# A change to a kernel

A Trainium2 kernel in Tile for eight cores. Each change is traced through the code before it is run; then its result is given, and at the end why.

## The inputs

From the reference program:

~~~python
D_MODEL = 1024
BATCH = 1
SEQ = 256
DEPTH = 2
CTX_LEN = 256
GRID_W = 64
BLOCK = 128
HEAD_DIM = 64
ROPE_THETA = 10000.0
EPS = 1e-6
ML_HEADS = 4
ML_DIM = 128
ML_WIDTH = ML_HEADS * ML_DIM
WIN_Q_HEADS = 8
WIN_KV_HEADS = 2
WINDOW = 128
WIN_WIDTH = WIN_Q_HEADS * HEAD_DIM
WIN_KV_WIDTH = WIN_KV_HEADS * HEAD_DIM
GLB_Q_HEADS = 8
GLB_KV_HEADS = 2
GLB_WIDTH = GLB_Q_HEADS * HEAD_DIM
GLB_KV_WIDTH = GLB_KV_HEADS * HEAD_DIM
N_BRANCH = 3
BRANCH_WIDTH = 512
D_FF = ((8 * D_MODEL + 3 * 256 - 1) // (3 * 256)) * 256
SPLITS = (ML_WIDTH, ML_WIDTH, ML_WIDTH, ML_WIDTH, 2 * ML_HEADS, 2 * ML_HEADS,
          WIN_WIDTH, WIN_KV_WIDTH, WIN_KV_WIDTH,
          GLB_WIDTH, GLB_KV_WIDTH, GLB_KV_WIDTH,
          N_BRANCH * D_MODEL)
D_IN = sum(SPLITS)
ML_F_OFF = 4 * ML_WIDTH + 2 * ML_HEADS
kernel_name = 'hybrid_mlstm_swa_axial_gqa_dit'
_drawn_inputs = setup_float32
def setup_float32(seed: int = 0) -> dict:
    key = jax.random.key(0)
    ks = jax.random.split(key, 24)
    f32 = jnp.float32
    def lin(k, shape, fan_in):
        return jax.random.normal(k, shape, f32) * fan_in ** -0.5
    def gain(k, shape):
        return 1.0 + 0.05 * jax.random.normal(k, shape, f32)
    b_in = 0.02 * jax.random.normal(ks[8], (DEPTH, D_IN), f32)
    f_bias = 3.0 + 3.0 * jax.random.uniform(ks[9], (DEPTH, 2 * ML_HEADS), f32)
    b_in = b_in.at[:, ML_F_OFF:ML_F_OFF + 2 * ML_HEADS].set(f_bias)
    return {
        'x': jax.random.normal(ks[0], (BATCH, SEQ, D_MODEL), f32),
        'c': jax.random.normal(ks[1], (BATCH, D_MODEL), f32),
        'ctx': jax.random.normal(ks[2], (BATCH, CTX_LEN, D_MODEL), f32),
        'c_ctx': jax.random.normal(ks[3], (D_MODEL,), f32),
        'w_mod': lin(ks[4], (DEPTH, D_MODEL, 6 * D_MODEL), D_MODEL),
        'b_mod': 0.02 * jax.random.normal(ks[5], (DEPTH, 6 * D_MODEL), f32),
        'norm1_g': gain(ks[6], (DEPTH, D_MODEL)),
        'w_in': lin(ks[7], (DEPTH, D_MODEL, D_IN), D_MODEL),
        'b_in': b_in,
        'ml_norm_g': gain(ks[10], (DEPTH, ML_HEADS, ML_DIM)),
        'win_sink': jax.random.normal(ks[11], (DEPTH, WIN_Q_HEADS), f32),
        'qn_g': gain(ks[12], (DEPTH, HEAD_DIM)),
        'kn_g': gain(ks[13], (DEPTH, HEAD_DIM)),
        'w_br': lin(ks[14], (DEPTH, N_BRANCH, BRANCH_WIDTH, D_MODEL), BRANCH_WIDTH),
        'w_o': lin(ks[15], (DEPTH, D_MODEL, D_MODEL), D_MODEL),
        'norm2_g': gain(ks[16], (DEPTH, D_MODEL)),
        'w_ff1': lin(ks[17], (DEPTH, D_MODEL, D_FF), D_MODEL),
        'w_ff3': lin(ks[18], (DEPTH, D_MODEL, D_FF), D_MODEL),
        'w_ff2': lin(ks[19], (DEPTH, D_FF, D_MODEL), D_FF),
        'final_g': gain(ks[20], (D_MODEL,)),
    }
def setup_float32(seed=0):
    import zlib
    import numpy as np
    out = dict(_drawn_inputs(seed))
    spreads = {}
    factors = {'ml_norm_g': 4.197, 'win_sink': 8.0, 'qn_g': 8.0, 'kn_g': 8.0}
    for name, (base, spread) in spreads.items():
        noise = np.random.default_rng([zlib.crc32(name.encode()), seed]).standard_normal(out[name].shape)
        drawn = base * np.exp(spread * noise) if base else spread * noise
        out[name] = jnp.asarray(drawn.astype(out[name].dtype))
    for name, factor in factors.items():
        out[name] = (out[name] * factor).astype(out[name].dtype)
    return out
def setup_inputs():
    return {k: jnp.asarray(v).astype(jnp.bfloat16) for k, v in setup_float32(0).items()}
~~~

## The kernel

This version passes the check below. Parts that the changes do not touch are left out, as marked.

~~~python
import numpy as np
import concourse.bass as bass
import concourse.tile as tile
from concourse import mybir
from concourse.kernels.custom_comms.mesh import (
    tile_mesh_allgather_device,
    tile_mesh_alltoall_device,
)
F32 = mybir.dt.float32
F16 = mybir.dt.float16
BF = mybir.dt.bfloat16
AF = mybir.ActivationFunctionType
OP = mybir.AluOpType
# ... lines 14 to 19 left out
CQ, CWQ, CK, CWK, CV, CWV, CIF, CO, CG, CW = 0, 128, 272, 400, 544, 672, 800, 816, 944, 1328
FT = [(0, 128), (128, 128), (256, 96)]
def input_shard_spec():
    return {
# ... lines 24 to 28 left out
        "w_mod": (None, ALL, None),
# ... lines 30 to 68 left out
def kernel(tc, ins, outs):
    nc = tc.nc
    with tc.manual_schedule(engines={mybir.EngineType.SP, mybir.EngineType.PE}):
        _body(tc, nc, ins, outs)
def _body(tc, nc, ins, outs):
    V, S, G, T, SY = nc.vector, nc.scalar, nc.gpsimd, nc.tensor, nc.sync
# ... lines 75 to 79 left out
    with ExitStack() as es:
        wp = es.enter_context(tc.sbuf_pool(name="wp", bufs=1))
        cp = es.enter_context(tc.sbuf_pool(name="cp", bufs=1))
# ... lines 83 to 88 left out
        def keep_warm(n):
            for _ in range(n):
                T.matmul(warm[:], idbf, t_cb[:, 0:512], start=True, stop=True)
        def act(out, in_, func, bias=None, scale=None, **kw):
# ... lines 93 to 97 left out
            return S.activation(out, in_, func, **a, **kw)
        LNEXP, TANH = "natural_log_exp_and_others", "exp_and_others"
        def order(later, first):
            tc.add_manual_dep(later.ins, first.ins.name, mybir.DependencyInfo(mybir.DependencyClass.NoSync, mybir.DependencyReason.DATA), reason="table set order")
        sets = dict(cur=None, ln=[], th=[])
        def use_ln():
            p = S.preload_act_table_set(LNEXP)
# ... lines 105 to 107 left out
        def use_tanh():
            p = S.preload_act_table_set(TANH)
# ... lines 110 to 112 left out
        def lnx(out, in_, func, **kw):
            i = act(out, in_, func, **kw)
            order(i, sets["cur"])
            sets["ln"].append(i)
            return i
        def tanh(out, in_, **kw):
            i = act(out, in_, AF.Tanh, **kw)
            order(i, sets["cur"])
            sets["th"].append(i)
            return i
        use_ln()
        pidv = V.partition_id()
        def chain(b, a):
            tc.add_manual_dep(b.ins, a.ins.name, mybir.DependencyInfo(mybir.DependencyClass.Sync, mybir.DependencyReason.DATA), reason="bulk load depth")
        xo = ap.tile([64, 1024], BF, name="xo", tag="a2ar")
        SY.dma_start(out=xo[0:32, :], in_=ins["ctx"].rearrange("o t d -> (o t) d"))
        SY.dma_start(out=xo[32:64, :], in_=ins["x"].rearrange("o t d -> (o t) d"))
        t_cb = cp.tile([128, 640], BF, name="t_cb")
        S.dma_start(out=t_cb[:], in_=nc.inline_tensor(cb_np.astype(bfa), name="cb")[:])
        crow = cp.tile([2, 128], BF, name="crow")
        G.dma_start(out=crow[0:1, :], in_=ins["c_ctx"].rearrange("(o k) -> o k", o=1))
        G.dma_start(out=crow[1:2, :], in_=ins["c"][:, :])
        t_c16 = cp.tile([128, 384], F16, name="t_c16")
        S.dma_start(out=t_c16[:], in_=nc.inline_tensor(c16_np, name="c16")[:])
        wm0 = ap.tile([128, 2048], BF, name="wm0", tag="a2as")
        bulk = [SY.dma_start(out=wm0[:], in_=ins["w_mod"][0][:, 0:2048])]
        pid = SY.partition_id()
# ... lines 140 to 145 stand in the diff
                chain(b, bulk[-depth[0]])
            bulk.append(b)
        rows = cp.tile([64, 128], BF, name="rows")
        V.memset(rows[:], 1.0)
        brow = cp.tile([96, 128], BF, name="brow")
        G.dma_start(out=rows[0:16, :], in_=ins["norm1_g"].rearrange("l (f p) -> (l f) p", p=128))
        G.dma_start(out=brow[:], in_=ins["b_mod"].rearrange("l (f p) -> (l f) p", p=128))
        G.dma_start(out=rows[16:32, :], in_=ins["norm2_g"].rearrange("l (f p) -> (l f) p", p=128))
        G.dma_start(out=rows[32:40, :], in_=ins["final_g"].rearrange("(f p) -> f p", p=128))
        G.dma_start(out=rows[40:42, 64:128], in_=ins["qn_g"][:, :])
        G.dma_start(out=rows[42:44, 64:128], in_=ins["kn_g"][:, :])
        binr = a1.tile([2, 3600], BF, name="binr", tag="yall1")
        bing = a1.tile([2, 3072], BF, name="bing", tag="yall0")
        G.dma_start(out=binr[:], in_=ins["b_in"][:, 0:3600])
        G.dma_start(out=bing[:], in_=ins["b_in"][:, 3600:6672])
        SY.dma_start(out=rows[44:46, :], in_=ins["ml_norm_g"][:, bass.ds(hd, 1), :].rearrange("l o e -> (l o) e"))
# ... lines 162 to 166 left out
        idbf, mwa, mwb, bdbf, onesbf = (t_cb[:, 128 * i:128 * i + 128] for i in range(5))
        idf, jf, trif, tritf, onesf = (t_cf[:, 128 * i:128 * i + 128] for i in range(5))
        win, wbr, wo, wf1, wf3, wf2 = [], [], [], [], [], []
        def load_win(l):
            w = wp.tile([128, 8, CW], BF, name=f"win{l}", tag="win", bufs=2)
            src = ins["w_in"][l].rearrange("(k p) n -> p k n", p=128)
            def pair(dst, base, off):
                for i in range(2):
                    bdma(w[:, :, dst + 64 * i:dst + 64 * i + 64], src[:, :, bass.ds(off + base + 768 * i, 64)])
            def one(dst, off):
                bdma(w[:, :, dst:dst + 128], src[:, :, bass.ds(off, 128)])
            one(CV, hd * 128 + 1024)
            bdma(w[:, :, CIF:CIF + 16], src[:, :, 2048:2064])
# ... lines 180 to 194 stand in the diff
            bdma(b[0:64, 4:12, :], ins["w_br"][l, 1].rearrange("(k p) n -> p k n", p=64))
            bdma(b[64:128, 4:12, :], ins["w_br"][l, 2].rearrange("(k p) n -> p k n", p=64))
            wbr.append(b)
            o = wp.tile([128, 1024], BF, name=f"wo{l}")
            bdma(o[:], ins["w_o"][l])
            wo.append(o)
        def load_ffn(l):
            f1 = wp.tile([128, 8, 352], BF, name=f"wf1{l}", tag="wf1")
            bdma(f1[:], ins["w_ff1"][l].rearrange("(k p) n -> p k n", p=128))
            wf1.append(f1)
            f3 = wp.tile([128, 8, 352], BF, name=f"wf3{l}", tag="wf3")
            bdma(f3[:], ins["w_ff3"][l].rearrange("(k p) n -> p k n", p=128))
            wf3.append(f3)
            f2 = wp.tile([128, 3, 1024], BF, name=f"wf2{l}", tag="wf2")
            bdma(f2[:, 0:2, :], ins["w_ff2"][l][0:256].rearrange("(k p) n -> p k n", p=128))
            bdma(f2[0:96, 2, :], ins["w_ff2"][l][256:352])
            wf2.append(f2)
        def load_rest(l):
# ... lines 213 to 224 stand in the diff
        V.memset(mhalf[:], -0.5)
        oneb = cp.tile([128, 1], F32, name="oneb")
        V.memset(oneb[:], 1.0)
        junk = ap.tile([64, 1024], BF, name="junk", tag="mW")
        ss0 = cp.tile([64, 1], F32, name="ss0")
        act(junk[:], xo[:], AF.Square, scale=1.0 / 32, accum_out=ss0[:])
        crp = pa.tile([128, 2], BF, name="crp", tag="pa")
        T.transpose(crp[:], crow[:], idbf[0:2, 0:2])
        ce = cp.tile([128, 2], F32, name="ce")
        lnx(ce[:], crp[:], AF.Exp, scale=-1.0)
        ce1 = cp.tile([128, 2], F32, name="ce1")
        V.tensor_scalar(ce1[:], ce[:], 1.0, None, OP.add)
        ce2 = cp.tile([128, 2], F32, name="ce2")
        V.reciprocal(ce2[:], ce1[:])
        cs = cp.tile([128, 2], F16, name="cs")
# ... lines 240 to 244 left out
        xn = ap.tile([64, 1024], F16, name="xn", tag="a2as")
        V.tensor_scalar(xn[:], xo[:], rs0[:], None, OP.mult)
        xnp = pa.tile([128, 8, 64], F16, name="xnp", tag="pa")
# ... lines 248 to 250 left out
        for s in (0, 1):
            xm = ap.tile([128, 256], F16, name="hmine", tag=f"hmine{s}")
            hmc = V.tensor_copy(xm[:].rearrange("p (f t) -> p f t", f=8), xnp[:, :, 32 * s:32 * s + 32])
            x_ = cp.tile([128, 8, 8, 32], F16, name=f"xg{s}", tag=f"hT{s}")
            tile_mesh_allgather_device(tc, x_[:].rearrange("p r f t -> p r (f t)"), xm[:], "R p f -> S p R f",
# ... lines 256 to 258 left out
        for l in range(2):
            mods.append(dict(md=cp.tile([128, 2, 48], F32, name=f"mod{l}"),
                             A=cp.tile([128, 2, 2, 8], F32, name=f"modA{l}"),
                             hg=cp.tile([128, 2, 8], F32, name=f"modhg{l}"),
                             hg2=cp.tile([128, 2, 8], F32, name=f"modhk{l}")))
        def modulation_a(parts, early):
            n = sum(t1 - t0 for _, t0, t1 in parts)
# ... lines 266 to 274 left out
            tile_mesh_allgather_device(tc, al[:], mine[:], "R p f -> S p R f", replica_groups=GROUPS, stream="m")
            return al
        def modulation_b(parts, al):
            n = sum(t1 - t0 for _, t0, t1 in parts)
            sm = cp.tile([128, n, 2], F32, name=f"modsum{n}")
            V.tensor_reduce(sm[:].rearrange("p t s -> p (t s)"), al[:].rearrange("p r f -> p f r"), AX.X, OP.add)
            o = 0
            for l, t0, t1 in parts:
                m = mods[l]
                for s in range(2):
                    V.tensor_tensor(m["md"][:, s, t0:t1], sm[:, o:o + t1 - t0, s], bmod[:, l, t0:t1], OP.add)
                o += t1 - t0
                for i, (k, gof) in enumerate(((1, 8 * l), (4, 16 + 8 * l))):
                    if t0 <= 8 * k and 8 * k + 8 <= t1:
                        for s in range(2):
                            V.scalar_tensor_tensor(m["A"][:, i, s, :], m["md"][:, s, 8 * k:8 * k + 8], 1.0, vec[:, gof:gof + 8], OP.add, OP.mult)
                if t1 == 48:
                    V.tensor_scalar(m["hg"][:], m["md"][:, :, 16:24], 0.5, None, OP.mult)
                    V.tensor_scalar(m["hg2"][:], m["md"][:, :, 40:48], 0.5, None, OP.mult)
        EARLY, LATE = [(0, 0, 16)], [(0, 16, 48), (1, 0, 48)]
        onel = cp.tile([2, 2, 128], BF, name="onel")
        for l in range(2):
            V.tensor_copy(onel[:, l, :], idbf[0:2, l:l + 1].to_broadcast([2, 128]))
        al0 = modulation_a(EARLY, True)
        keep_warm(16)
        G.dma_start(out=t_cf[:], in_=nc.inline_tensor(cf_np, name="cf")[:])
        G.dma_start(out=snkb[:], in_=ins["win_sink"].rearrange("l h -> (l h)").partition_broadcast(128))
# ... lines 302 to 304 left out
        T.transpose(vp[:, 0:64], rows[:], idbf[0:64, 0:64])
        T.transpose(vp[:, 128:224], brow[:], idbf[0:96, 0:96])
# ... lines 307 to 310 left out
        modulation_b(EARLY, al0)
        with tc.issue_after(hmc.ins):
            pk = cp.tile([2, CW], BF, name="pk")
            hv, gv_ = (pidv // 2) * 128, (pidv // 4) * 64
            def bcopy(dst, off, n):
                V.tensor_copy(pk[:, dst:dst + n], binr[:, off if isinstance(off, slice) else bass.ds(off, n)])
            V.tensor_copy(pk[:, CIF:CIF + 16], binr[:, 2048:2064])
            for dst, base in ((CV, 1024), (CK, 512), (CQ, 0), (CO, 1536)):
                bcopy(dst, hv + base, 128)
            for i in range(2):
                bcopy(CWV + 64 * i, gv_ + 2704 + 768 * i, 64)
                bcopy(CWK + 64 * i, gv_ + 2576 + 768 * i, 64)
                bcopy(CWQ + 64 * i, pidv * 64 + 2064 + 768 * i, 64)
            for i in range(3):
                V.tensor_copy(pk[:, CG + 128 * i:CG + 128 * i + 128], bing[:, bass.ds(pidv * 128 + 1024 * i, 128)])
# ... lines 326 to 334 left out
        V.memset(Rt[0:3, :, 0, :], 1.0)
        V.memset(Rt[0:3, :, 1, :], 0.0)
        msel = cp.tile([6, 2], F32, name="msel")
        V.memset(msel[:, 0:1], 0.0)
        V.memset(msel[0:3, 0:1], 1.0)
        V.memset(msel[:, 1:2], 1.0)
        V.memset(msel[0:3, 1:2], 0.0)
        zr = cp.tile([2, 1], F32, name="zr")
        V.memset(zr[:], 0.0)
        az = cp.tile([128, 4, 4], F32, name="az")
# ... lines 345 to 352 stand in the diff
        V.memset(Vt[:, :, :, 64:66], 1.0)
        xres = {}
        hT = {}
        xrp = pa.tile([128, 8, 64], BF, name="xrp", tag="pa")
        for f in range(8):
            T.transpose(xrp[:, f, :], xo[:, 128 * f:128 * f + 128], idbf[0:64, 0:64])
        for s in (0, 1):
            xr = cp.tile([128, 8, 32], F32, name=f"xres{s}")
            S.copy(xr[:], xrp[:, :, 32 * s:32 * s + 32])
            xres[s] = xr
        for s in (0, 1):
            h = cp.tile([128, 8, 256], F16, name=f"hC{s}", tag=f"hC{s}")
            md, A = mods[0]["md"], mods[0]["A"]
            for f in range(8):
                hv_ = h[:, f, :].rearrange("p (r t) -> p r t", t=32)
                if f % 3 == 2:
# ... lines 369 to 375 stand in the diff
        with tc.issue_after(hlast.ins):
            bcol = cp.tile([128, 8, 2], F32, name="bcol")
            V.tensor_copy(bcol[:], bp[:])
            gbh = cp.tile([128, 3, 2], F32, name="gbh")
            V.tensor_scalar(gbh[:], bcol[:, 5:8, :], 0.5, None, OP.mult)
            mlg = cp.tile([128, 2], F32, name="mlg")
            V.tensor_scalar(mlg[:], vec[:, 44:46], 0.5, None, OP.mult)
            qg = cp.tile([128, 2], F32, name="qg")
            V.tensor_scalar(qg[:], vec[:, 40:42], 0.125, None, OP.mult)
            kg = vec[:, 42:44]
            bgain = cp.tile([128, 2, 2], F32, name="bgain")
            V.tensor_tensor(bgain[:, 0, :], bcol[:, 3, :], qg[:], OP.mult)
            V.tensor_tensor(bgain[:, 1, :], bcol[:, 4, :], kg, OP.mult)
            snk = cp.tile([128, 2], F32, name="snk")
            V.tensor_copy(snk[:], snkb[:])
            mown = cp.tile([128, 2, 2, 128], BF, name="mown")
            V.tensor_copy(mown[:].rearrange("p j d q -> p (j d) q"), t_mask[:, :, bass.ds((pidv % 2) * 128, 128)])
            cosg, rotg = {}, {}
            for l in range(2):
                for i, g in enumerate((qg, kg)):
                    c_ = cp.tile([128, 256], F32, name=f"cosg{l}{i}")
                    V.tensor_scalar(c_[:], t_rope[:, 0:256], g[:, l:l + 1], None, OP.mult)
# ... lines 398 to 404 stand in the diff
            xr = xres[s][:, :, i0:i0 + n]
            sq = ap.tile([128, 8, n], BF, name="nsq", tag=f"nsq{n}")
            V.tensor_tensor(sq[:], xr, xr, OP.mult)
            ps = pa.tile([n, 8], F32, name="nps", tag="pa")
            for f in range(8):
                T.matmul(ps[:, 0:1], sq[:, f, :], onesbf[:, 0:1], start=(f == 0), stop=(f == 7))
            vc = ap.tile([n, 1], F32, name="nvc")
            V.tensor_scalar(vc[:], ps[:, 0:1], 1.0 / 1024, EPS, OP.mult, OP.add)
            rc = ap.tile([n, 1], F32, name="nrc")
            G.tensor_tensor(rc[:], vc[:], mhalf[0:n], OP.pow)
            return rc
        def receive(s, part, rc, gate, l=None, which=None):
            i0, n = part
            bc = lambda col: col.unsqueeze(2).to_broadcast([128, 8, n])
# ... lines 419 to 425 stand in the diff
            if which is None:
                return
            yield
            rc = rms_col(s, part)
            xa = ap.tile([128, 8, n], F32, name="nxa", tag="nxa")
            V.tensor_tensor(xa[:], xr, bc(mods[l]["A"][:, which, s, :]), OP.mult)
            dg = ap.tile([n, n], F32, name="ndg")
            V.tensor_scalar(dg[:], idf[0:n, 0:n], rc[:], None, OP.mult)
            yield
            rs = pa.tile([128, n], F32, name="nrs", tag="pa")
            T.matmul(rs[:], onesf[0:n, :], dg[:], start=True, stop=True)
            t1 = ap.tile([128, 8, n], F32, name="nt1", tag="nt1")
            V.tensor_tensor(t1[:], xa[:], rs[:].unsqueeze(1).to_broadcast([128, 8, n]), OP.mult)
            tag = f"{s}" if part != LO else "0"
            hm = ap.tile([128, 8 * n], F16, name="hmine", tag=f"hmine{tag}")
            V.tensor_tensor(hm[:].rearrange("p (f t) -> p f t", f=8), t1[:],
                            bc(mods[l]["md"][:, s, 24 * which:24 * which + 8]), OP.add)
            h = cp.tile([128, 8, 8, n], F16, name="hTn", tag=f"hT{tag}")
            tile_mesh_allgather_device(tc, h[:].rearrange("p r f t -> p r (f t)"), hm[:], "R p f -> S p R f",
                                       replica_groups=GROUPS, stream=f"s{tag}")
# ... lines 446 to 457 stand in the diff
            tag = f"{s}" if part != LO else "0"
            rc = ap.tile([128, 8, 8 * n], BF, name="a2ar", tag="a2ar")
            tile_mesh_alltoall_device(tc, rc[:], send[:], replica_groups=GROUPS, stream=f"s{tag}")
            return rc
        def layer(l):
            qs = (0, 1) if l == 0 else (1,)
            bias = lambda i: bcol[:, i, l:l + 1]
            w = win[l]
# ... lines 466 to 472 stand in the diff
            Kt = a1.tile([128, 512], F16, name="Kt")
            def qk(s, isk):
                def store(x, y, op):
                    if isk:
                        V.tensor_tensor(Kt[:, 256 * s:256 * s + 256], x[:], y[:], op)
                    else:
                        for a in range(2):
                            V.tensor_tensor(Qz[64 * a:64 * a + 64, a, 256 * s:256 * s + 256], x[64 * a:64 * a + 64], y[64 * a:64 * a + 64], op)
                bi = 4 if isk else 3
                ps = proj(CWK if isk else CWQ, s)
# ... lines 483 to 497 left out
                q1 = ap.tile([128, 256], F16, name="q1")
                V.scalar_tensor_tensor(q1[:], ps[:], bias(bi), rs[:], OP.add, OP.mult)
                yield
                pr = pa.tile([128, 256], F32, name="qrot", tag="pa")
                T.matmul(pr[:], rotg[l, isk][:], q1[:], start=True, stop=True)
                u1 = ap.tile([128, 256], F32, name="qu1")
                G.tensor_tensor(u1[:], q1[:], cosg[l, isk][:], OP.mult)
                u2 = ap.tile([128, 256], F32, name="qu2")
                V.tensor_tensor(u2[:], pr[:], t_rope[:, 256:512], OP.mult)
                store(u1, u2, OP.add)
            ifg = a1.tile([128, 4, 4], F32, name="ifg")
            def vproj(ch):
# ... lines 510 to 516 stand in the diff
                V.tensor_copy(Vt[:, ch, :, 0:64], ps[:, 128:256].rearrange("p (a d) -> p a d", a=2))
            def ck(s):
                ps = proj(CK, s)
                act(km[:, 256 * s:256 * s + 256], ps[:], AF.Identity, bias=bias(1), scale=1.0)
            def gate_chain():
                fx = ifg[:, :, 2:4]
                t0 = a1.tile([128, 4, 2], F32, name="lf0")
                V.scalar_tensor_tensor(t0[:], fx, -1.0, fx, OP.mult, OP.max)
                t1 = a1.tile([128, 4, 2], F32, name="lf1")
                lnx(t1[:], t0[:], AF.Exp, scale=-1.0)
                t2 = a1.tile([128, 4, 2], F32, name="lf2")
                lnx(t2[:], t1[:], AF.Ln, bias=oneb[:])
                lf = a1.tile([128, 2, 2, 2], F32, name="lf")
                fv = ifg[:].rearrange("p (s c) a -> p s c a", c=2)
                tv = t2[:].rearrange("p (s c) a -> p s c a", c=2)
                V.scalar_tensor_tensor(lf[:, 0], fv[:, :, :, 2], 0.0, tv[:, :, :, 0], OP.min, OP.subtract)
# ... lines 533 to 545 stand in the diff
                V.tensor_copy(bnv[:, :, :, 0], bpv[:, 0])
                V.tensor_copy(bnv[:, :, :, 1], bpv[:, 1, :, ::-1])
                V.tensor_tensor(az[:, :, 0::3], ifg[:, :, 0:2], bn[:], OP.subtract)
                def split3(src, name):
                    n = src.shape[1]
                    o = a1.tile([128, n, 2, 3], BF, name=name)
                    r = a1.tile([128, n, 2], F32, name=name + "r")
                    V.tensor_copy(o[:, :, :, 0], src)
                    V.tensor_tensor(r[:], src, o[:, :, :, 0], OP.subtract)
                    V.tensor_copy(o[:, :, :, 1], r[:])
                    V.tensor_tensor(o[:, :, :, 2], r[:], o[:, :, :, 1], OP.subtract)
# ... lines 557 to 564 left out
                for ch in range(4):
                    T.transpose(np_[:, 128 * ch:128 * ch + 128], a3[:, ch, :], idbf)
                S.copy(Lt[0:6].rearrange("p c t -> p (c t)"), np_[:])
                MM = a1.tile([2, 2, 2, 128], F32, name="MM")
                V.tensor_tensor_scan(MM[:].rearrange("p s c t -> p (s c t)"), zr[:].to_broadcast([2, 512]), rp[:], 0.0, OP.max, OP.max)
                Mo = a1.tile([2, 2, 2, 128], F32, name="Mo")
                V.tensor_copy(Mo[:, 0], MM[:, :, bass.ds(pidv % 2, 1), :].rearrange("p s o t -> p (s o) t"))
                V.tensor_copy(Mo[:, 1], MM[:, :, bass.ds(1 - pidv % 2, 1), ::-1].rearrange("p s o t -> p (s o) t"))
# ... lines 573 to 581 left out
                mp = pa.tile([6, 2, 128], BF, name="mrow", tag="pa")
                for s in range(2):
                    T.transpose(mp[:, s, :], m3_[:, s, :], idbf)
                for d in range(2):
                    V.tensor_scalar(Rt[32:38, :, d, :], mp[:], msel[:, d:d + 1], None, OP.mult)
                nm = a1.tile([128, 2, 2], F32, name="nm")
                V.tensor_tensor(nm[:], ng[:], bnv[:, :, bass.ds(pidv % 2, 1), :].rearrange("p s o d -> p (s o) d"), OP.subtract)
                en = a1.tile([128, 2, 2], F32, name="en")
                act(en[:], nm[:], AF.Exp)
                env["en"] = en
            qm = a1.tile([128, 2, 128], F16, name="qm")
# ... lines 593 to 599 stand in the diff
                        T.matmul(ps[:, 128 * i:128 * i + 128], w[:, k, col:col + 128], ho[:, k, :], start=(k == 0), stop=(k == 7))
                V.tensor_scalar(qm[:, s, :], ps[:, 0:128], bias(0), float(128 ** -0.5), OP.add, OP.mult)
                act(og[:, s, :], ps[:, 128:256], AF.Identity, bias=bias(2), scale=1.0)
            def o_gate(s):
                tanh(og[:, s, :], og[:, s, :], scale=0.5)
                V.tensor_scalar(og[:, s, :], og[:, s, :], mlg[:, l:l + 1], mlg[:, l:l + 1], OP.mult, OP.add)
            ys = {s: a1.tile([128, 384], F16, name="ysend", tag=f"ysend{s}") for s in qs}
            def attention(s):
                nk = 2 if s == 0 else 4
                q0 = 256 * s
                yt = ap.tile([128, 2, 128], F16, name="yt")
                Ds, sks, Ps = [], [None, None], []
                for a in range(2):
                    D = ap.tile([128, 2, 128], F16, name="D")
                    mx = ap.tile([128, 2], F32, name="mx")
                    masked = a == 0 and s == 1
                    for b in range(2):
# ... lines 617 to 619 left out
                        if masked:
                            o = 256 + 128 * (1 - b)
                            T.matmul(ps[:, o:o + 128], idbf, mwa if b == 1 else mwb, start=True, stop=False, skip_group_check=True)
                        T.matmul(ps, Qz[:, a, q0 + 128 * b:q0 + 128 * b + 128], Kt[:, 0:128 * nk], start=not masked, stop=True, skip_group_check=masked)
# ... lines 624 to 633 left out
                    Ds.append(D)
# ... lines 635 to 637 left out
                for a in range(2):
# ... lines 639 to 642 left out
                    for jp in range(nk // 2):
                        ps = pm.tile([128, 2, 256], F32, name="stp", tag="pm")
                        for i in range(2):
                            j = 2 * jp + i
                            mk = masked and jp == 1
                            if mk:
                                b = 1 - i
                                T.matmul(ps[:, i, 128 * b:128 * b + 128], idbf, mwb if b == 1 else mwa, start=True, stop=False, skip_group_check=True)
                            T.matmul(ps[:, i, :], Kt[:, 128 * j:128 * j + 128], Qz[:, a, q0:q0 + 256], start=not mk, stop=False, skip_group_check=mk)
                            T.matmul(ps[:, i, :], ones16, Df, start=False, stop=True, skip_group_check=mk)
                        act(P[:, 2 * jp:2 * jp + 2, :], ps[:], AF.Exp)
                    Ps.append(P)
                    yield
                for a in range(2):
# ... lines 657 to 662 left out
                    if a == 0:
                        V.tensor_tensor(rd[:], po[:, :, 64], sk[:], OP.add)
# ... lines 665 to 667 left out
                    V.tensor_tensor(yt[:, :, 64 * a:64 * a + 64], po[:, :, 0:64], rd[:].unsqueeze(2).to_broadcast([128, 2, 64]), OP.mult)
                    yield
                pt = pa.tile([128, 2, 128], F16, name="ytp", tag="pa")
                for b in range(2):
                    T.transpose(pt[:, b, :], yt[:, b, :], id16)
                S.copy(ys[s][:, 128:384], pt[:].rearrange("p b q -> p (b q)"))
            def mlstm(s):
# ... lines 675 to 680 left out
                for jp in range(nk // 2):
                    pw = pm.tile([128, 2, 2, 128], F32, name="mwarg", tag="pm")
                    own = jp == s
                    for i in range(2):
# ... lines 685 to 687 left out
                        if own:
                            T.matmul(o, idbf, mown[:, i].rearrange("p d q -> p (d q)"), start=False, stop=True)
                    W = ap.tile([128, 2, 2, 128], F32, name="mW")
                    act(W[:], pw[:], AF.Exp)
                    Pm = ap.tile([128, 2, 2, 128], F16, name="mP")
                    for d in range(2):
                        V.tensor_tensor(Pm[:, :, d, :], W[:, :, d, :], pS[:, 2 * jp:2 * jp + 2, :], OP.mult)
                    Pms.append(Pm)
# ... lines 696 to 708 left out
                V.scalar_tensor_tensor(hs[:], pn[:, 1, 0:128], rd[:, 1:2], h0[:], OP.mult, OP.add)
# ... lines 710 to 712 left out
                V.tensor_scalar(sc[:], sc[:], EPS, None, OP.add)
                rm = ap.tile([128, 1], F32, name="mrm")
                G.tensor_tensor(rm[:], sc[:], mhalf[:], OP.pow)
                z = ap.tile([128, 128], F16, name="mz")
                V.tensor_scalar(z[:], hs[:], rm[:], None, OP.mult)
                yield
                pz = pa.tile([128, 128], F16, name="mzt", tag="pa")
                T.transpose(pz[:], z[:], id16)
                V.tensor_tensor(ys[s][:, 0:128], pz[:], og[:, s, :], OP.mult)
            def exchange(s):
                ya_ = a1.tile([128, 8, 384], F16, name="yall", tag=f"yall{s}", bufs=1)
                tile_mesh_allgather_device(tc, ya_[:], ys[s][:], "R p f -> S p R f", replica_groups=GROUPS, stream=f"s{s}")
                ya[s] = ya_
            def gate(s, i):
                ps = proj(CG + 128 * i, s)
                th = a1.tile([128, 256], F16, name="thg", tag=f"thg{s}{i}")
                tanh(th[:], ps[:], bias=gbh[:, i, l:l + 1], scale=0.5)
                thg[s, i] = th
            thg, ya, rcv = {}, {}, {}
            def row_parallel(key, part, ws, us):
# ... lines 733 to 736 left out
                for g in range(8 // fp):
                    ps = pm.tile([128, fp, 8 * n], F32, name="ops", tag="pm")
                    for i in range(fp):
                        f = fp * g + i
                        for k, (w_, u_) in enumerate(zip(ws, us)):
# ... lines 742 to 746 left out
                    else:
                        S.copy(dst, srcv)
# ... lines 749 to 751 left out
            def merge(s, part=FULL):
                i0, n = part
                N = 8 * n
                wb = wbr[l]
                sub = lambda x: x.rearrange("p (r t) -> p r t", t=32)[:, :, i0:i0 + n]
                y = ya[s]
                pb_ = [pm.tile([128, N], F32, name="brp", tag="pm") for _ in range(3)]
                for h in range(4):
                    rhs = y[:, 2 * h:2 * h + 2, 0:128].rearrange("p c (r t) -> p c r t", t=32)[:, :, :, i0:i0 + n]
                    T.matmul(pb_[0][:], wb[:, h, :], rhs if n < 32 else y[:, 2 * h:2 * h + 2, 0:128], start=(h == 0), stop=(h == 3))
                for i in range(2):
                    for r in range(8):
                        T.matmul(pb_[1 + i][:], wb[64 * i:64 * i + 64, 4 + r, :], sub(y[64 * i:64 * i + 64, r, 128:384]), start=(r == 0), stop=(r == 7))
                m3 = []
                for i in range(3):
                    m = a1.tile([128, 8, n], F32, name="mrg", tag=f"mrg{i}")
                    V.scalar_tensor_tensor(m[:], sub(thg[s, i][:]), 1.0, pb_[i][:].rearrange("p (r t) -> p r t", t=n), OP.add, OP.mult)
                    m3.append(m)
                V.tensor_tensor(m3[0][:], m3[0][:], m3[1][:], OP.add)
                mg = ap.tile([128, 8, n], BF, name="mgd", tag="mgd")
                V.tensor_tensor(mg[:], m3[0][:], m3[2][:], OP.add)
                yield
                yield from row_parallel((s, part, 0), part, [wo[l]], [mg[:].rearrange("p r t -> p (r t)")])
            def ffn(s, part=FULL):
                N = 8 * part[1]
                h = h2[s, part]
                u = a1.tile([128, 3, N], BF, name="u", tag="u")
                for i, (f0, fn) in enumerate(FT):
                    if i:
# ... lines 781 to 787 stand in the diff
                    sl = ap.tile([128, N], F32, name="sl", tag="sl")
                    tanh(sl[0:fn, :], p1[0:fn, :], scale=0.5)
                    V.scalar_tensor_tensor(sl[0:fn, :], sl[0:fn, :], 1.0, p1[0:fn, :], OP.add, OP.mult)
                    V.tensor_tensor(u[0:fn, i, :], sl[0:fn, :], p3[0:fn, :], OP.mult)
                yield
                yield from row_parallel((s, part, 1), part, [wf2[l][0:fn, k, :] for k, (_, fn) in enumerate(FT)], [u[0:fn, k, :] for k, (_, fn) in enumerate(FT)])
            def recv1(s, part=FULL):
                yield from receive(s, part, rcv[s, part, 0], mods[l]["hg"][:, s, :], l, 1)
            def recv2(s, part=FULL):
                yield from receive(s, part, rcv[s, part, 1], mods[l]["hg2"][:, s, :], l + 1, 0 if l == 0 else None)
            return SimpleNamespace(vproj=vproj, ck=ck, qk=qk, chain=gate_chain, own=own_proj, o_gate=o_gate, att=attention,
                                   ml=mlstm, exchange=exchange, gate=gate, merge=merge, ffn=ffn, recv1=recv1, recv2=recv2)
        def run(*gens):
            for g in gens:
                next(g, None)
        def finish(g):
            for _ in g:
                pass
        A = layer(0)
        k0, k1, q0, q1 = A.qk(0, 1), A.qk(1, 1), A.qk(0, 0), A.qk(1, 0)
        c, a0, a1_, m0, m1 = A.chain(), A.att(0), A.att(1), A.ml(0), A.ml(1)
        A.vproj(0)
        A.vproj(1)
        run(k0)
        A.ck(0)
        A.vproj(2)
        A.vproj(3)
        run(k0, k1, q0, c, k1, q1, c, q0)
        A.ck(1)
        run(k1, q1)
        A.own(0)
        run(q1)
        use_tanh()
        A.o_gate(0)
        run(a0, c)
        A.own(1)
        A.o_gate(1)
        run(a0)
        A.gate(0, 0)
        alm = modulation_a(LATE, False)
        run(c, m0, m0, a0)
        A.gate(0, 1)
        run(a0, m0, a1_)
# ... lines 831 to 853 stand in the diff
        finish(f1)
        finish(r0)
        use_ln()
        r1 = A.recv2(1)
        B = layer(1)
        k0, k1, q1 = B.qk(0, 1), B.qk(1, 1), B.qk(1, 0)
        c, a1_, m1 = B.chain(), B.att(1), B.ml(1)
        B.vproj(0)
        run(r1)
        B.vproj(1)
        run(r1, k0, r1)
# ... lines 865 to 891 stand in the diff
            yield from B.recv2(1, part)
            yield
            xa = ap.tile([128, 8, n], F32, name="nxa", tag="nxa")
            V.tensor_tensor(xa[:], xres[1][:, :, i0:i0 + n], vec[:, 32:40].unsqueeze(2).to_broadcast([128, 8, n]), OP.mult)
            rc = rms_col(1, part)
            fm = ap.tile([n, 1024], BF, name="fm", tag="a2as")
            for h in range(2):
                pf = pm.tile([n, 4, 128], F32, name="pf", tag="pm")
                for f in range(4):
                    T.transpose(pf[:, f, :], xa[:, 4 * h + f, :], idf)
                V.tensor_scalar(fm[:, 512 * h:512 * h + 512], pf[:].rearrange("p f d -> p (f d)"), rc[:], None, OP.mult)
            fa = wp.tile([n, 8, 1024], BF, name="fa", tag="win", bufs=2)
            tile_mesh_allgather_device(tc, fa[:], fm[:], "R p f -> S p R f", replica_groups=GROUPS, stream=f"s{i0 // 16}")
            SY.dma_start(out=ov[i0:i0 + n], in_=fa[:])
        gl, gh = B.merge(1, LO), B.merge(1, HI)
        rl, rh = B.recv1(1, LO), B.recv1(1, HI)
        fl, fh = B.ffn(1, LO), B.ffn(1, HI)
# ... lines 909 to 915 stand in the diff
        run(fh, fh, fh, el, fh)
        finish(fh)
        finish(el)
        finish(eh)
~~~

## The check

Each version is built for the chip and then run in the instruction-level simulator with its race detector on. The run must end, and the outputs must be finite and agree with the reference within bounds. A version can fail by a data race, a semaphore race, a deadlock, NaN or inf, wrong values, a read of memory that it has not written, or a refusal by the build. The simulator fills memory that was never written with NaN and refuses most reads of bytes that still belong to an earlier tile. Tile gives a tile its slot at its first write; tiles of one tag take their slots in the order in which the code first writes them, while other ready work may be reordered; a deadlock over slots is found when the kernel is built.

## Change 1, to the kernel above

~~~diff
--- before.py
+++ after.py
@@ -140,6 +140,9 @@
         hd = pid // 2
         gd = pid // 4
         depth = [2]
+        def after(i):
+            for _ in range(depth[0]):
+                bulk.append(i)
         def bdma(out, in_):
             b = SY.dma_start(out=out, in_=in_)
             if len(bulk) >= depth[0]:
@@ -180,15 +183,17 @@
             pair(CWV, 2704, gd * 64)
             pair(CWK, 2576, gd * 64)
             one(CK, hd * 128 + 512)
-            pair(CWQ, 2064, pid * 64)
-            one(CQ, hd * 128)
-            one(CO, hd * 128 + 1536)
-            if l == 0:
-                bdma(wm1[:, 0:4096], ins["w_mod"][0][:, 2048:6144])
-                bdma(wm1[:, 4096:10240], ins["w_mod"][1])
-            for i in range(3):
-                one(CG + 128 * i, pid * 128 + 3600 + 1024 * i)
             win.append(w)
+            def rest():
+                pair(CWQ, 2064, pid * 64)
+                one(CQ, hd * 128)
+                one(CO, hd * 128 + 1536)
+                if l == 0:
+                    bdma(wm1[:, 0:4096], ins["w_mod"][0][:, 2048:6144])
+                    bdma(wm1[:, 4096:10240], ins["w_mod"][1])
+                for i in range(3):
+                    one(CG + 128 * i, pid * 128 + 3600 + 1024 * i)
+            return rest
         def load_attn_out(l):
             b = wp.tile([128, 12, 128], BF, name=f"wbr{l}")
             bdma(b[:, 0:4, :], ins["w_br"][l, 0].rearrange("(k p) n -> p k n", p=128))
@@ -213,12 +218,12 @@
             load_attn_out(l)
             load_ffn(l)
         wm1 = wp.tile([128, 10240], BF, name="wm1", tag="win", bufs=2)
-        load_win(0)
+        load_win(0)()
         wmt = lambda l, t: (wm0[:, 128 * t:128 * t + 128] if l == 0 and t < 16 else wm1[:, 128 * (t - 16 + 32 * l + 16 * l):128 * (t - 16 + 48 * l) + 128])
         depth[0] = 4
         load_rest(0)
         load_attn_out(1)
-        load_win(1)
+        load_win_rest = load_win(1)
         epsb = cp.tile([128, 1], F32, name="epsb")
         V.memset(epsb[:], EPS)
         mhalf = cp.tile([128, 1], F32, name="mhalf")
@@ -345,8 +350,6 @@
         V.memset(az[:], 0.0)
         Qz = cp.tile([128, 2, 512], F16, name="Qz")
         V.memset(Qz[:], 0.0)
-        lx = cp.tile([128, 2, 4], F32, name="lx")
-        V.memset(lx[:], 0.0)
         V1 = cp.tile([128, 4, 132], F16, name="V1")
         V.memset(V1[:, :, 128:132], 1.0)
         Vt = cp.tile([128, 4, 2, 66], F16, name="Vt")
@@ -369,7 +372,7 @@
                     act(hv_, xg[s][:, :, f, :], AF.Identity, bias=md[:, s, f:f + 1], scale=A[:, 0, s, f:f + 1])
                 else:
                     hlast = V.tensor_scalar(hv_, xg[s][:, :, f, :], A[:, 0, s, f:f + 1], md[:, s, f:f + 1], OP.mult, OP.add)
-            hT[s] = h
+            hT[s] = h[:].rearrange("p f (r t) -> p f r t", t=32)
         bp = pa.tile([128, 8, 2], BF, name="bp", tag="pa")
         for i, col in enumerate((CQ, CK, CO, CWQ, CWK, CG, CG + 128, CG + 256)):
             T.transpose(bp[:, i, :], pk[:, col:col + 128], idbf[0:2, 0:2])
@@ -398,7 +401,7 @@
                     r_ = cp.tile([128, 128], F16, name=f"rotg{l}{i}")
                     V.tensor_scalar(r_[:], rot16, g[:, l:l + 1], None, OP.mult)
                     cosg[l, i], rotg[l, i] = c_, r_
-        hcopy = [None]
+        marks = {}
         FULL, LO, HI = (0, 32), (0, 16), (16, 16)
         def rms_col(s, part=FULL):
             i0, n = part
@@ -419,7 +422,7 @@
             xr = xres[s][:, :, i0:i0 + n]
             ps = pa.tile([128, 8 * n], F32, name="rps", tag="pa")
             for r in range(8):
-                T.matmul(ps[:], idbf, rc[:, r, :], start=(r == 0), stop=(r == 7))
+                marks["rps"] = T.matmul(ps[:], idbf, rc[:, r, :], start=(r == 0), stop=(r == 7))
             t = ap.tile([128, 8, n], F32, name="rt", tag="rt")
             V.tensor_tensor(t[:], ps[:].rearrange("p (f t) -> p f t", f=8), bc(gate), OP.mult)
             V.tensor_tensor(xr, xr, t[:], OP.add)
@@ -446,12 +449,7 @@
             if which == 1:
                 h2[s, part] = h
                 return
-            hc = cp.tile([128, 8, 256], F16, name=f"hC{s}n", tag=f"hC{s}")
-            for i, e in enumerate((V.tensor_copy, S.copy)):
-                f0, f1 = ((0, 5), (5, 8))[i]
-                hcopy[0] = e(hc[:, f0:f1, :].rearrange("p f (r t) -> p f r t", t=32),
-                             h[:, :, f0:f1, :].rearrange("p r f t -> p f r t"))
-            hT[s] = hc
+            hT[s] = h[:].rearrange("p r f t -> p f r t")
         h2 = {}
         def all_to_all(s, part, send):
             n = part[1]
@@ -466,7 +464,7 @@
             def proj(col, s, n=128):
                 ps = pm.tile([128, 256], F32, name="proj", tag="pm")
                 for k in range(8):
-                    T.matmul(ps[:], w[:, k, col:col + n], hT[s][:, k, :], start=(k == 0), stop=(k == 7))
+                    T.matmul(ps[:], w[:, k, col:col + n], hT[s][:, k], start=(k == 0), stop=(k == 7))
                 return ps
             env = {}
             km = a1.tile([128, 512], F16, name="km")
@@ -510,7 +508,7 @@
                 s, b = ch // 2, ch % 2
                 ps = pm.tile([128, 272], F32, name="vps", tag="pm")
                 for k in range(8):
-                    T.matmul(ps[:], hT[s][:, k, 128 * b:128 * b + 128], w[:, k, CV:CV + 272], start=(k == 0), stop=False)
+                    marks["h1"] = T.matmul(ps[:], hT[s][:, k, 4 * b:4 * b + 4, :], w[:, k, CV:CV + 272], start=(k == 0), stop=False)
                 T.matmul(ps[:], onel[:, l, :], pk[:, CV:CV + 272], start=False, stop=True)
                 V.tensor_copy(ifg[:, ch, :], ps[:, 256:272].rearrange("p (a h) -> p a h", h=4)[:, :, bass.ds(pidv // 2, 1)].rearrange("p a o -> p (a o)"))
                 S.copy(V1[:, ch, 0:128], ps[:, 0:128])
@@ -533,13 +531,10 @@
                 V.scalar_tensor_tensor(lf[:, 1], fv[:, :, ::-1, 3], 0.0, tv[:, :, ::-1, 1], OP.min, OP.subtract)
                 bp_ = pa.tile([128, 2, 4], F32, name="bps", tag="pa")
                 lfw = lf[:].rearrange("p d s c -> p d (s c)")
-                V.tensor_copy(lx[:, :, 1:2], lfw[:, :, 0:1])
-                for n in (2, 3):
-                    V.tensor_tensor(lx[:, :, n:n + 1], lx[:, :, n - 1:n], lfw[:, :, n - 1:n], OP.add)
-                lfv = lf[:].rearrange("p d s c -> p d (s c)")
-                T.matmul(bp_[:, 0, :], trif, lfv[:, 0, :], start=True, stop=False, skip_group_check=True)
-                T.matmul(bp_[:, 1, :], tritf, lfv[:, 1, :], start=False, stop=False, skip_group_check=True)
-                T.matmul(bp_[:], onesf, lx[:], start=False, stop=True, skip_group_check=True)
+                T.matmul(bp_[:, 0, :], trif, lfw[:, 0, :], start=True, stop=False, skip_group_check=True)
+                T.matmul(bp_[:, 1, :], tritf, lfw[:, 1, :], start=False, stop=False, skip_group_check=True)
+                for n in range(3):
+                    T.matmul(bp_[:, :, n + 1:4], onesf, lfw[:, :, n:n + 1].to_broadcast([128, 2, 3 - n]), start=False, stop=(n == 2), skip_group_check=True)
                 bn = a1.tile([128, 4, 2], F32, name="bn")
                 bnv = bn[:].rearrange("p (s c) d -> p s c d", c=2)
                 bpv = bp_[:].rearrange("p d (s c) -> p d s c", c=2)
@@ -593,7 +588,7 @@
             og = a1.tile([128, 2, 128], F32, name="og")
             def own_proj(s):
                 ho = a1.tile([128, 8, 128], F16, name="hown", tag=f"hown{s}")
-                V.tensor_copy(ho[:], hT[s][:, :, bass.ds((pidv % 2) * 128, 128)])
+                V.tensor_copy(ho[:].rearrange("p f (r t) -> p f r t", t=32), hT[s][:, :, bass.ds((pidv % 2) * 4, 4), :])
                 ps = pm.tile([128, 256], F32, name="qops", tag="pm")
                 for i, col in enumerate((CQ, CO)):
                     for k in range(8):
@@ -781,7 +776,7 @@
                         yield
                     p1 = pm.tile([128, N], F32, name="f1", tag="pm")
                     for k in range(8):
-                        T.matmul(p1[0:fn, :], wf1[l][:, k, f0:f0 + fn], h[:, :, k, :], start=(k == 0), stop=(k == 7))
+                        marks["f1"] = T.matmul(p1[0:fn, :], wf1[l][:, k, f0:f0 + fn], h[:, :, k, :], start=(k == 0), stop=(k == 7))
                     p3 = pm.tile([128, N], F32, name="f3", tag="pm")
                     for k in range(8):
                         T.matmul(p3[0:fn, :], wf3[l][:, k, f0:f0 + fn], h[:, :, k, :], start=(k == 0), stop=(k == 7))
@@ -831,23 +826,25 @@
         A.gate(0, 2)
         run(a0, a0, a1_, m0, a0)
         A.exchange(0)
-        run(m1, m1)
+        run(m1, m1, a1_, a1_, m1)
+        modulation_b(LATE, alm)
+        g0, g1 = A.merge(0), A.merge(1)
+        run(a1_, a1_, m1, a1_)
+        A.exchange(1)
         A.gate(1, 0)
-        run(a1_)
+        run(g0)
         A.gate(1, 1)
-        run(a1_, m1)
-        modulation_b(LATE, alm)
         A.gate(1, 2)
-        g0, g1 = A.merge(0), A.merge(1)
-        run(a1_, a1_, g0, m1, a1_)
-        A.exchange(1)
         finish(g0)
         r0, r1 = A.recv1(0), A.recv1(1)
         run(g1, r0)
         finish(g1)
         run(r0, r0, r1, r1)
         f0, f1 = A.ffn(0), A.ffn(1)
-        run(f0, r1)
+        run(f0)
+        after(marks["f1"])
+        load_win_rest()
+        run(r1)
         finish(f0)
         r0 = A.recv2(0)
         run(f1, f1, r0, f1, r0, f1, r0)
@@ -865,27 +862,25 @@
         finish(r1)
         B.ck(0)
         run(k0)
+        keep_warm(7)
+        B.vproj(2)
         depth[0] = 2
-        bulk.append(hcopy[0])
-        bulk.append(hcopy[0])
+        after(marks["h1"])
         load_ffn(1)
-        B.vproj(2)
         B.vproj(3)
-        run(k1, q1, c, k1)
+        run(k1, q1, c, k1, c)
         B.ck(1)
-        run(c, q1, k1)
+        run(q1, k1)
         B.own(1)
-        run(q1)
+        run(c, q1)
         use_tanh()
         B.o_gate(1)
-        run(a1_, c)
-        B.gate(1, 0)
-        run(a1_, c, m1, m1, a1_)
-        B.gate(1, 1)
-        run(m1, a1_, a1_)
-        B.gate(1, 2)
-        run(m1, a1_, a1_)
+        run(m1, a1_, c, a1_)
+        run(m1, a1_, m1, a1_, a1_, m1, a1_, a1_)
         B.exchange(1)
+        for i in range(3):
+            B.gate(1, i)
+        keep_warm(3)
         ov = outs[0].rearrange("o (r p) d -> p (o r) d", p=32)
         def final(part):
             i0, n = part
@@ -909,7 +904,12 @@
         run(gl, gh)
         finish(gl)
         finish(gh)
-        run(rl, rl, rh, rl, rh)
+        run(rl)
+        keep_warm(3)
+        run(rl, rh, rl)
+        keep_warm(4)
+        run(rh)
+        keep_warm(4)
         run(fl, rh)
         finish(fl)
         el, eh = final(LO), final(HI)
~~~

### Trace

1. Hunks in order.
- `after(i)`: appends one instruction `depth[0]` times to `bulk`.
- `load_win`: splits into a first part and a returned `rest()`; tag `win`, two slots.
- `load_win(0)()` and `load_win_rest = load_win(1)`.
- `lx` and its memset are gone.
- `hT[s]` becomes a `[128, 8, 8, 32]` view (p f r t), first over `hC{s}`, later directly over the gathered `hTn` (tag `hT{s}`); the copy into `hC{s}n` is gone.
- `marks` holds the matmuls `rps`, `h1` and `f1`.
- `proj`, `vproj` and `own_proj` index the 4-D view.
- `gate_chain`: three broadcast matmuls into `bp_` replace the `lx` matmul.
- Layer 0 and layer 1 orders change; `keep_warm` calls are added.

2. `after` and `bdma`. At `load_win_rest()`, `depth[0]` is 4, so four copies of `marks["f1"]` end `bulk`. First transfer: `bulk[-4]` is copy 1; the fourth takes copy 4; the fifth takes the first transfer. The mark is the k=7 matmul of `i=0`, because `run(f0)` stops at the yield under `if i:`. It precedes on PE. For `load_ffn(1)` the depth is 2 and the mark is the last k of `B.vproj(2)`. Both names are set before being read.

3. Does deferring half of `win1` leave columns unwritten before a read? First part: CV, CIF, CWV, CWK, CK. Layer 1 starts with `B.vproj(0)` (CV..CV+272, thus CV, CWV and CIF up to 816) and `k0` (CWK). CWQ, CQ, CO and CG are written by `rest()`, called before `B = layer(1)`. Every later reader follows its writer in the code, so the tracked read-after-write holds.

4. Could SP block in a cycle? SP is in manual order. `win1` is the third `win` tile and waits for `win0` or `wm1` to be released. `A.gate(1,1)` and `A.gate(1,2)`, the last readers of `win0`, now follow `run(g0)`, which needs `exchange(0)`. If mesh traffic queued on SP behind `win1`, that would be circular. But the first `xg` gather already stands after `load_win(1)` in code, and both `win0`'s and `wm1`'s last readers follow work that needs `xg`; the version that passes would then never have started. So the gathers do not wait behind that load. The remaining SP transfers wait only on earlier work: no cycle.

5. `hT` lifetimes. In layer 0, `recv1` writes `hT{s}`, `ffn(s)` reads it, then `recv2(s)` refills the tag. For s=0, `finish(f0)` precedes `A.recv2(0)`; for s=1, `finish(f1)` precedes `A.recv2(1)`. In layer 1, `hT[0]` lies in slot `hT0`, last read by `k0`, `B.vproj(0..1)` and `B.ck(0)`. The next `hT0` tile is `B.recv1(1, LO)`, after all of them. `hT[1]` is read by `k1`, `q1`, `vproj(2..3)`, `ck(1)`, `own(1)` and `for i in range(3): B.gate(1, i)`; the next `hT1` tile is `recv1(1, HI)`, after the merges. The slot is thus released by reads ahead of the new gather on PE and DVE. The peers' readiness protocol is unseen, but these tags were already reused through it.

6. Is `hT[1]` bound in time? `receive` with `which=0` has two yields. `run(r1)`, then `run(r1, k0, r1)`, gives three calls, so the gather and assignment are done before `B.vproj(2)`. `k0` reads s=0, set by the three calls on `r0` plus `finish(r0)`.

7. Shapes. `proj`: `hT[s][:, k]` is `[128, 8, 32]` into `ps` of 256 columns, the form `ffn` uses with `h[:, :, k, :]`. Column 32r+t is token 32r+t, as before. `vproj`: stationary `[128, 4, 32]`; for b=1, r=4..7 is tokens 128..255. In layer 1 its steps are 256 and 1, within one partition. The Trainium skill says fast weight load takes packed or strided chunks of 32 columns; each 32-run here is contiguous. `own_proj`: `ds((pidv % 2) * 4, 4)` is the former 128 tokens; three free dims on both sides of a copy.

8. `bp_`. The old column j got the sum of columns 0..j-1. New: n=0 adds lf0 to columns 1..3, n=1 adds lf1 to 2..3, n=2 adds lf2 to 3. The sums agree, per direction. Output shapes are `[128,2,3]`, `[128,2,2]`, `[128,2,1]`, equal to the broadcasts. Bits: the first matmul has start and clears the bank; the second finds its columns clear and overwrites, setting them; the three then accumulate, since all eight columns are set. That matches the skill's PSUM rule of one `first_mm` per bank with disjoint columns. A moving source with step 0 is only a read.

9. Layer 0 order. Calls on `a1_`: 1, 2, then 4, then 7; formerly also 7. `m1`: 4 both ways. `exchange(1)` follows the seventh and the fourth. `g0` needs `thg[0, i]`, `ya[0]` and `wo`: all earlier. `g1` needs `thg[1, i]`: gates 1,0 to 1,2 precede `run(g1, r0)`. `modulation_b(LATE)` moves earlier, still after `alm`; it writes `md` 16:48 and `hg`, read later.

10. Layer 1 order. `c` is called twice, then once in `run(c, q1)`, then in `run(m1, a1_, c, a1_)`: four, as before. But now `m1`'s first segment runs before `c`'s fourth, which writes `Rt[32:38]` and `env["en"]`. Does that segment read `Rt`? Its first yield falls in left-out lines. `mlstm` needs four calls, hence three yields, one shown before `pz`. The printed loop body over `jp` carries none, and `pS` is filled ahead of the loop in lines left out. A yield between `pS` and the loop would make segment one need only `km` and `qm`, both ready after `ck(1)` and `own(1)`. The printed lines show no stale read, though they do not settle it: the residual risk here.

11. If so, `pS` holds a PSUM slot across two attention segments. `merge` fills three `brp` tiles of tag `pm` in turn, so at least three slots likely exist; attention's score tiles drain through other engines without waiting for `pS`. Slots come from a free pool, so there is no circle.

12. Table sets: `lnx` stays in chain code called before `use_tanh()`; later `Exp` lies in `exp_and_others` with tanh. `keep_warm` rewrites `warm` in PE order; its pool is left out, and nothing printed reads it. `lx` has no remaining printed reader.

13. Weighing: the riskiest new accesses are the direct matmul reads of the gathered `hTn`, closed by the three gates placed before `recv1(1, HI)` and by `B.ck(0)` before `recv1(1, LO)`. Second is `m1` before the last `c`, which would give wrong values if the first segment read `Rt`; nothing printed shows that. The forecast is a pass.

Verdict before the run: it passes the check (chance of passing: 77 in 100).

### Result

The version was refused by the build.

~~~text
AssertionError: matmul: the stationary operand (lhsT) lowers to [[2048, 128], [256, 4], [1, 32]], which must be a [K, M] pattern with exactly one free dimension (got 3 dims including the partition dim); slice or rearrange lhsT so its free dims merge (the compiler back end: "RHS AP can only have one free dimension")
~~~

## Trying a fix

The message, printed whole, refuses a stationary operand with two free dimensions, [256, 4] and [1, 32]. In `vproj` the stationary is `hT[s][:, k, 4 * b:4 * b + 4, :]`. In layer 0 the view lies over `hC{s}`, where r steps 32 and merges with t. `hT[s] = h[:].rearrange("p r f t -> p f r t")` puts layer 1 over the gathered tile: r steps 8*32 = 256, so 4 runs of 32 cannot merge, and `B.vproj(0)` is refused. `proj` uses the view as moving operand, and `own_proj` copies it first; both may stay. The repair must give `vproj` a stationary operand whose free dims merge into one. Refilling the `hC{s}` tag for `vproj` alone does so in slots that already exist, and keeps the other readers on the gathered tile.

~~~diff
--- before.py
+++ after.py
@@ -357,4 +357,5 @@
         xres = {}
         hT = {}
+        hstat = {}
         xrp = pa.tile([128, 8, 64], BF, name="xrp", tag="pa")
         for f in range(8):
@@ -374,4 +375,5 @@
                     hlast = V.tensor_scalar(hv_, xg[s][:, :, f, :], A[:, 0, s, f:f + 1], md[:, s, f:f + 1], OP.mult, OP.add)
             hT[s] = h[:].rearrange("p f (r t) -> p f r t", t=32)
+            hstat[s] = h
         bp = pa.tile([128, 8, 2], BF, name="bp", tag="pa")
         for i, col in enumerate((CQ, CK, CO, CWQ, CWK, CG, CG + 128, CG + 256)):
@@ -451,4 +453,8 @@
                 return
             hT[s] = h[:].rearrange("p r f t -> p f r t")
+            hc = cp.tile([128, 8, 256], F16, name=f"hC{s}n", tag=f"hC{s}")
+            for e, f0, f1 in ((V.tensor_copy, 0, 5), (S.copy, 5, 8)):
+                e(hc[:, f0:f1, :].rearrange("p f (r t) -> p f r t", t=32), hT[s][:, f0:f1])
+            hstat[s] = hc
         h2 = {}
         def all_to_all(s, part, send):
@@ -509,5 +515,5 @@
                 ps = pm.tile([128, 272], F32, name="vps", tag="pm")
                 for k in range(8):
-                    marks["h1"] = T.matmul(ps[:], hT[s][:, k, 4 * b:4 * b + 4, :], w[:, k, CV:CV + 272], start=(k == 0), stop=False)
+                    marks["h1"] = T.matmul(ps[:], hstat[s][:, k, 128 * b:128 * b + 128], w[:, k, CV:CV + 272], start=(k == 0), stop=False)
                 T.matmul(ps[:], onel[:, l, :], pk[:, CV:CV + 272], start=False, stop=True)
                 V.tensor_copy(ifg[:, ch, :], ps[:, 256:272].rearrange("p (a h) -> p a h", h=4)[:, :, bass.ds(pidv // 2, 1)].rearrange("p a o -> p (a o)"))
~~~

Each stationary slice now has one free dimension of 128 adjacent elements in both layers. The refilled `hC{s}` tile has the shape and tag of the first, whose last readers, the layer 0 gates, stand before `recv2`, so neither space nor slots grow. The build stopped at the first layer 1 `vproj`, so everything after it is untested: the strided copy in `own_proj`, and `m1` before the last `c`, whose left-out lines likely read no `Rt` first. These weigh less than the cure. Chance of passing: 83 in 100.

The patched version was refused by the build.

~~~text
(TensorCopy: I-607)Source Kernel "test_kernel:timed_kernel"File "kernel.py",line 573 [INTERNAL_ERROR] [NCC_IBIR243] Access pattern out of bounds. Pattern: [[512,2],[256,2],[-1,128]] - Please open a support ticket at https:/issues/new. You may also be able to obtain more information using the 'XLA_IR_DEBUG' and 'XLA_HLO_DEBUG' environment variables.
~~~

### A second try, on top of the first

The first fault is gone and another one that it hid now shows: no stationary operand is named. Counted through the hunks, line 573 of the patched file is likely the copy into `Mo[:, 1]`, and its pattern fits: `MM` has 512 elements per partition, s steps 256, t steps -1 over 128. The start is 127 + 128 * (1 - `pidv % 2`), partly in a register. Checked from a static part below 127, the run passes element 0. Why it was accepted before is not printed; likely the new offsets of `own_proj` on the same `pidv % 2` changed how starts are split. The repair must not combine a reversed run with a register-held start. Reversing the static output gives the same permutation and takes no space; `own_proj` may stay.

~~~diff
--- before.py
+++ after.py
@@ -571,5 +571,5 @@
                 Mo = a1.tile([2, 2, 2, 128], F32, name="Mo")
                 V.tensor_copy(Mo[:, 0], MM[:, :, bass.ds(pidv % 2, 1), :].rearrange("p s o t -> p (s o) t"))
-                V.tensor_copy(Mo[:, 1], MM[:, :, bass.ds(1 - pidv % 2, 1), ::-1].rearrange("p s o t -> p (s o) t"))
+                V.tensor_copy(Mo[:, 1, :, ::-1], MM[:, :, bass.ds(1 - pidv % 2, 1), :].rearrange("p s o t -> p (s o) t"))
                 yield
                 mc = pa.tile([128, 2, 2], F32, name="mcol", tag="pa")
~~~

The source now runs upward from 128 * (1 - `pidv % 2`), like the copy into `Mo[:, 0]`, and ends within the 512 elements. The output starts at the static 256 + 127 and stays in its half, each element written once, with the same values as before. The risks are that the split of the start is not the true cause, that the verifier stops at another access behind this one, and the early `m1` segment. These are sizeable. Chance of passing: 66 in 100.

The patched version passed the check.

The build accepts the patched version and it passes; it was not run on a chip. The patch cures the operand fault for the check and gives up the direct read in `vproj`, whose two copies return. The second patch ran only on top of the first. It writes the same values as the copy it replaces, so it only gets past the verifier's refusal, and no run shows a fault in what that copy would have done. "The repair must not combine a reversed run with a register-held start" is false as a rule: the kernel before the change held that line and passed. The split of the start remains a guess.

## Why change 1 failed

The deciding rule comes from the first message: `lhsT` must be a [K, M] pattern with exactly one free dimension. A moving operand may keep several, as `h[:, :, k, :]` in `ffn` shows. Before the change the copy into `hC{s}n` protected layer 1: it stood in f, token order, so `hT[s][:, k, 128 * b:128 * b + 128]` was one run at step 1. The change removed that copy.

The second refusal rests on another rule: the verifier holds the whole run of an access within its tensor. The reported pattern fits the read of `MM` for `Mo[:, 1]`. By its values that read was in bounds: it starts at 127 or 255 in each s and runs down to 0 or 128. The same line passed in the kernel before the change, so the line alone does not explain the message, and no run shows what made it fail here. The patch takes the reversal to the static output, with the same permutation.

On a chip. The build refuses this version, so no program exists and nothing reaches a chip.

The trace in hindsight. Step 7 went wrong. It wrote down the right pattern, "stationary `[128, 4, 32]`" and "In layer 1 its steps are 256 and 1, within one partition", then closed on the skill's remark that fast weight load takes packed or strided chunks of 32 columns. That remark describes how weights are read over the XBUSes; it does not say that `lhsT` may carry two free dims. Step 13 repeated the slip: it called the direct matmul reads of the gathered `hTn` closed on grounds of slot lifetime alone.

No step dealt with the copy into `Mo[:, 1]`, which the change does not touch. Reading the hunks gave no ground to expect that refusal.

Step 10 left open whether `m1` may precede the last `c`. The patched version keeps that order and passed.

To carry over. When a change drops a copy and lets matmuls read a rearranged view, find which calls use it as `lhsT` and compute its steps in each layer: the stationary free dims must merge into one, while a moving operand may keep several, as `ffn` does here.
